# A change to a kernel

A Trainium2 kernel in raw Bass. Each change is traced through the code before it is run; then its result is given, and at the end why.

## The inputs

From the reference program:

~~~python
D_MODEL = 1024
BATCH = 1
SEQ = 256
DEPTH = 1
CTX_LEN = 256
GRID_W = 64
HEAD_DIM = 64
GQA_HEADS = 8
GQA_KV_HEADS = 2
GQA_GROUP = GQA_HEADS // GQA_KV_HEADS
DIFF_HEADS = 4
DIFF_V_DIM = 2 * HEAD_DIM
MIX_WIDTH = GQA_HEADS * HEAD_DIM + DIFF_HEADS * DIFF_V_DIM
A_Q_COLS = GQA_HEADS * HEAD_DIM
A_KV_COLS = GQA_KV_HEADS * HEAD_DIM
B_QK_COLS = DIFF_HEADS * 2 * HEAD_DIM
B_V_COLS = DIFF_HEADS * DIFF_V_DIM
QKV_COLS = A_Q_COLS + 2 * A_KV_COLS + 2 * B_QK_COLS + B_V_COLS
Q_BLOCK = 128
ROPE_THETA = 10000.0
N_EXPERTS = 32
TOP_K = 4
D_FF = D_MODEL
SWIGLU_ALPHA = 1.702
SWIGLU_LIMIT = 7.0
EXPERT_BLOCK = 128
N_MOD = 6
EPS = 1e-6
DEPTH_2 = 2
N_MIXERS = 2
N_RET = (DEPTH_2 + 1) // 2
N_S5 = DEPTH_2 // 2
RET_HEADS = 4
RET_DK = D_MODEL // RET_HEADS
RET_DV = 2 * RET_DK
RET_QK = RET_HEADS * RET_DK
RET_V = RET_HEADS * RET_DV
RET_PROJ = 2 * RET_QK + 2 * RET_V
RET_CHUNK = 128
ROPE_BASE = 10000.0
S5_GROUP = 16
S5_GROUPS = D_MODEL // S5_GROUP
S5_STATE = 64
def setup_inputs(seed=0):
    out = dict(first_inputs(seed))
    for name, value in second_inputs(seed + 1).items():
        if name != "x":
            out[name + "_2"] = value
    return out
def setup_inputs(seed=0):
    import zlib
    import numpy as np
    out = dict(_drawn_inputs(seed))
    spreads = {}
    factors = {'g_attn': 3.538,
     'gqa_q_norm': 8.0,
     'gqa_k_norm': 8.0,
     'b_router': 3.978,
     'b_in': 8.0,
     'b_out': 8.0,
     's5_lam_re_2': 64.0,
     's5_log_dt_2': 16.211,
     's5_b_re_2': 25.743,
     's5_b_im_2': 24.979,
     's5_c_re_2': 23.706,
     's5_c_im_2': 28.024,
     'ffn_conv_b_2': 5.172,
     'final_norm_g_2': 7.944,
     'diff_subln': 3.825,
     's5_lam_im_2': 5.839}
    for name, (base, spread) in spreads.items():
        noise = np.random.default_rng([zlib.crc32(name.encode()), seed]).standard_normal(out[name].shape)
        drawn = base * np.exp(spread * noise) if base else spread * noise
        out[name] = __import__('jax').numpy.asarray(drawn.astype(out[name].dtype))
    for name, factor in factors.items():
        out[name] = (out[name] * factor).astype(out[name].dtype)
    return out
~~~

## The kernel

This version passes the check below. Parts that the changes do not touch are left out, as marked.

~~~python
from contextlib import ExitStack
import numpy as np
import concourse.bass as bass
from concourse import mybir
F32 = mybir.dt.float32
I32 = mybir.dt.int32
U32 = mybir.dt.uint32
ALU = mybir.AluOpType
ACT = mybir.ActivationFunctionType
AX_X = mybir.AxisListType.X
P = 128
T = 256
# ... lines 13 to 23 left out
E = 32
# ... lines 25 to 27 left out
PAIRS = E // 2
MAX_JOBS = T * TOP_K // CAP
# ... lines 30 to 53 left out
RING = 6
# ... lines 55 to 72 left out
for _name, _width in (
    ("ident", P), ("ones", P), ("eps", 1), ("pick", 8), ("head_ones", P), ("rope_perm", P), ("rope_cos", T),
    ("rope_sin", T), ("before", P), ("slots", (BLOCKS + 1) * CAP), ("experts", E),
# ... lines 76 to 82 left out
def constants():
# ... lines 84 to 92 left out
    for d in range(P):
        first = d % 32 < 16
        perm[d + 16 if first else d - 16, d] = -1.0 if first else 1.0
# ... lines 96 to 106 left out
    put("experts", np.broadcast_to(np.arange(E), (P, E)))
# ... lines 108 to 112 left out
    put("eps", np.full((P, 1), EPS))
# ... lines 114 to 154 left out
    chunks, slabs, bank, use = {}, {}, {}, {}
# ... lines 156 to 158 left out
        turn.update(among=banks, next=0)
# ... lines 160 to 257 left out
EARLY_SLABS = 1
MOE_SLABS = 12 * PAIRS - EARLY_SLABS
HELD_EXPERT = (3, 7)
MOE_0 = SLABS_1 - EARLY_SLABS
def slot_at(n):
    return (n + 1) % RING
def places():
    slot, full, freed = {}, {}, {}
    loads = [0] * RING
    for n in range(SLABS_1 + MOE_SLABS):
        loads[slot_at(n)] += 1
        if n < SLABS_1:
            slot[SLAB_KEYS[n]], full[SLAB_KEYS[n]] = slot_at(n), 16 * loads[slot_at(n)]
    for j in HELD_EXPERT:
        loads[slot_at(MOE_0 + j)] -= 1
    queue = [(slot_at(MOE_0 + n), None) for n in range(RING)]
    held = []
    for key in SLAB_KEYS[SLABS_1:]:
# ... lines 276 to 282 left out
        slot[key], full[key] = at, 16 * loads[at]
        queue.append((at, key))
    return slot, full, freed, [at for at, _ in held]
# ... lines 286 to 295 left out
def transformer_blocks_kernel(nc, small, const, xT, cT, pos, w_ada, w_qkv, w_o, w_router, w_in,
# ... lines 297 to 299 left out
    with ctx:
# ... lines 301 to 318 left out
        psum = ctx.enter_context(nc.psum_tensor("psum", [P, 8, BANK], F32))
# ... lines 320 to 478 left out
        ring_full = [sem(f"ring_full{i}") for i in range(RING)]
# ... lines 480 to 520 left out
        held_in = [sem(f"held_expert_in{n}") for n in range(len(HELD_EXPERT))]
# ... lines 522 to 570 left out
        class ExpertSems:
            def __init__(self):
# ... lines 573 to 575 left out
                self.gather_ready = sem("gather_ready")
                self.x_copied = sem("x_copied")
# ... lines 578 to 587 left out
        moe = ExpertSems()
# ... lines 589 to 698 left out
        def _(sp):
# ... lines 700 to 703 left out
            def load_slot(at, src):
                sp.dma_start(in_ring(at, src), src).then_inc(ring_full[at], 16)
            def load(n, src):
                load_slot(slot_at(n), src)
# ... lines 708 to 722 left out
            def load_held(n):
                src = expert_source(2 + HELD_EXPERT[n] % 2, HELD_EXPERT[n] // 2)
                for kk, at, out in held_expert_w[n]:
                    sp.dma_start(out, src[:, kk, at:at + out.shape[1]]).then_inc(held_in[n], 16)
            for q in range(12 - EARLY_SLABS):
# ... lines 728 to 736 left out
                else:
                    sp.wait_ge(moe.rows_done, {6: 1, 7: 1, 8: 2, 9: 3, 10: 3}[q])
                load(SLABS_1 + q, expert_source(j % 2, j // 2))
            def pair_left(i, j):
                if j < 2:
                    sp.wait_ge(moe.product_ready, i * 6 - 2)
                elif j < 4:
                    sp.wait_ge(moe.rows_done, i * 4)
                elif j < 6:
                    sp.wait_ge(moe.product_ready, i * 6)
                else:
                    sp.wait_ge(moe.rows_done, i * 4 + (j // 2 - 2))
            for j in range(12):
                if j == 2:
                    sp.wait_ge(moe.x_ready, 8)
                    load_held(1)
                if j in HELD_EXPERT:
                    continue
                if j - 6 in HELD_EXPERT:
                    sp.wait_ge(moe.rows_done, 4)
                else:
                    pair_left(1, j)
                load(MOE_0 + j, expert_source(2 + j % 2, j // 2))
            with sp.Fori(2, PAIRS) as i:
                for j in range(12):
                    pair_left(i, j)
                    load(MOE_0 + j, expert_source(i * 2 + j % 2, j // 2))
            sp.wait_ge(over_ready, 1)
            n_jobs = sp.value_load(jobs[0:1, MAX_JOBS + 2:MAX_JOBS + 3], min_val=0, max_val=MAX_JOBS)
            def last_pair_left(j):
                if j < 2:
                    sp.wait_ge(moe.product_ready, 6 * PAIRS - 2)
                elif j < 4:
                    sp.wait_ge(moe.rows_done, 4 * PAIRS)
                else:
                    sp.wait_ge(moe.product_ready, 6 * PAIRS)
            def job_left(n, j):
                if j in (3, 5):
                    sp.wait_ge(moe.product_ready, n * 6 + (6 * PAIRS - 6 + j + 1))
                else:
                    sp.wait_ge(moe.rows_done, n * 4 + (4 * PAIRS - 4 + (j + 1 if j < 3 else 4)))
            with sp.If(n_jobs > 0):
                with sp.Fori(0, n_jobs) as i:
                    job = sp.value_load(jobs[0:1, bass.ds(i, 1)], min_val=0, max_val=(BLOCKS - 1) * E)
                    for j in range(6):
# ... lines 782 to 784 left out
                        sp.dma_start(in_ring(slot_at(MOE_0 + j), src), src).then_inc(again_full[j], 16)
            for n, key in enumerate(SLAB_KEYS[SLABS_1:]):
                if n < RING:
                    last_pair_left(n)
                    job_left(n_jobs, n)
# ... lines 790 to 802 left out
        def _(pe):
# ... lines 804 to 812 left out
            def arrived(key):
                pe.wait_ge(ring_full[SLOT[key]], FULL[key])
            def features(key, rhs, per_chunk, k_tiles=KD, m_tiles=4, first=None, within=None):
                arrived(key)
                w = slab(key)
                for m in range(m_tiles):
# ... lines 819 to 824 left out
                    for k in range(k_tiles):
                        if m == 0 and first:
                            first(k)
# ... lines 828 to 886 left out
            features("qa", lambda k: h_all[:, k, T:N_KEYS], 2, first=h_tiles(1), within=lambda: norm(0))
# ... lines 888 to 1013 left out
                if k1 == KD and m % 2:
                    end(ins)
            arrived("wo0")
            for i in range(4):
                copied(pe, ("oa", i))
            for m in range(4):
                wo_tile(0, m, 0, 4)
            for i in range(2):
                pe.wait_ge(qk_square, 3 + i)
                nc.tensor.matmul(psum[:, 4 + i, :], con("ones"), flat(sq[:, 2 * i:2 * i + 2, :]),
                                 start=True, stop=True).then_inc(onorm_ready, 1)
            arrived("wo1")
            for m in range(4):
                wo_tile(1, m, 0, 4)
            for key in GAP_KEYS[:2]:
                modulation_rows(key)
            pe.wait_ge(mix_ready, 1)
            for n in range(2):
                for m in range(4):
                    wo_tile(n, m, 4, KD)
            norm(2)
            for key in GAP_KEYS[2:4]:
                modulation_rows(key)
            begin(("router", 0))
            pe.wait_ge(router_in, 16)
            for k in range(KD):
                q = k % 4
                pe.wait_ge(h_ready, H_BASE[2] + k + 1)
                ins = nc.tensor.matmul(bank(("router", 0))[32 * q:32 * q + 32, 0:T], w_rt[:, k, :], h_moe[:, k, :],
                                       start=(k < 4), stop=(k >= 4))
            end(ins)
            for c in range(4):
                if c == 2:
                    begin(("logits", 0))
                    copied(pe, ("router", 0))
                    for t in range(TT):
                        ins = nc.tensor.matmul(bank(("logits", 0))[:, t * E:t * E + E], gates_t[:, t * P:t * P + P],
                                               eye32, start=True, stop=True)
                    end(ins)
                begin(("htok", c))
                for m in range(4):
                    k = 4 * (c % 2) + m
                    ins = nc.tensor.transpose(bank(("htok", c))[:, m * P:m * P + P],
                                              h_moe[:, k, (c // 2) * P:(c // 2) * P + P], con("ident"))
                end(ins)
            modulation_rows(GAP_KEYS[4])
            begin(("pos", 0))
            pe.wait_ge(mask_ready, 1)
            b = bank(("pos", 0))
            nc.tensor.matmul(b[:, 0:E], con("before"), mask[:, 0, :], start=True, stop=True)
            nc.tensor.matmul(b[:, E:2 * E], con("ones"), mask[:, 0, :], start=True, stop=False)
            nc.tensor.matmul(b[:, E:2 * E], con("before"), mask[:, 1, :], start=False, stop=True)
            nc.tensor.matmul(b[:, 2 * E:3 * E], con("ones"), mask[:, 0, :], start=True, stop=False)
            end(nc.tensor.matmul(b[:, 2 * E:3 * E], con("ones"), mask[:, 1, :], start=False, stop=True))
            begin(("gates", 0))
            pe.wait_ge(mask_ready, 2)
            for t in range(TT):
                ins = nc.tensor.matmul(bank(("gates", 0))[0:E, t * P:t * P + P], gate[:, t, :],
                                       con("ident"), start=True, stop=True)
            end(ins)
            for c in range(4):
                copied(pe, ("htok", c))
            copied(pe, ("pos", 0))
            modulation_cols(5)
            def gather(s, halves, n):
                width = CAP * halves
                pe.wait_ge(s.sel_ready, n)
                for c in range(2):
                    for m in range(4):
                        k = 4 * c + m
                        for t in range(TT):
                            ins = nc.tensor.matmul(psum[:, c, m * P:m * P + width],
                                                   h_tok[:, t, k * P:k * P + P], sel[:, t, 0:width],
                                                   start=(t == 0), stop=(t == TT - 1))
                    ins.then_inc(s.gather_ready, 1)
            def scatter(s, at, free_at, y, g):
                for c in range(4):
                    pe.wait_ge(s.x_free[c % 2], free_at + c // 2)
                    for m in range(2):
                        k = 2 * c + m
# ... lines 1094 to 1100 stand in the diff
                        full(halves * j + e)
                    last = j - j0 == n_slabs - 1
                    order = [(kk, p) for kk in range(k_tiles) for p in banks]
                    if last or halves == 1:
                        order.sort(key=lambda t: t[1])
                    for kk, p in order:
                        k = k_tiles * (j - j0) + kk
                        for e in range(halves):
                            at = CAP * (e if halves == 2 else k % 2)
                            w = tile(halves * j + e, k_tiles, kk, BANK * (p - banks[0]))
                            ins = nc.tensor.matmul(psum[at:at + CAP, p, :], act[:, k, CAP * e:CAP * e + CAP],
                                                   w, start=(k < 3 - halves), stop=(k >= KD - 3 + halves))
                        if last and kk == k_tiles - 1:
                            ins.then_inc(s.product_ready, 1)
                    if not last:
                        ins.then_inc(s.rows_done, 1)
                def up(j):
                    rows(j, x_e, UP_TILES, 4, (0, 1, 2, 3), 0)
                def down(j):
                    rows(j, lin, DOWN_TILES, 2, (4, 5), 4)
                def turn_h(c):
                    pe.wait_ge(s.h_copied, i * 4 + (c + 1))
                    pe.wait_ge(s.x_free[c % 2], i * 4 + (c // 2 + 1))
                    for m in range(4):
                        out, of = psum[:, 6 + c % 2, m * P:m * P + width], h_cat[:, c, m * P:m * P + P]
                        if halves == 2:
                            ins = nc.tensor.transpose(out, of, con("ident"))
# ... lines 1128 to 1139 stand in the diff
                    scatter(s, 4, i * 4 + 3, b_out_sb[0:E, :], gates_t[0:E, :])
                else:
                    pe.wait_ge(s.y_copied, i * 2)
                    scatter(s, 4, i * 4 + 3, y_slot, g_slot)
                for t in range(TT):
                    ins = nc.tensor.transpose(psum[:, 2, t * P:t * P + P], gsel[:, t, :], con("ident"))
                ins.then_inc(s.gates_turned, 1)
                pe.wait_ge(s.act_ready, i + 1)
                down(4)
                pe.wait_ge(s.gates_copied, i + 1)
                down(5)
            def last_scatter(s, n):
                pe.wait_ge(s.y_copied, n * 2)
                scatter(s, 0, n * 4 + 1, y_slot, g_slot)
            gather(moe, 2, 1)
            def tile_in_ring(j, k_tiles, kk, n0):
                return in_rows(slot_at(MOE_0 + j), k_tiles)[:, kk, n0:n0 + BANK]
            def first_full(j):
                if j == 2:
                    pe.wait_ge(early_in, 16)
                else:
                    n = SLABS_1 + j if j < 2 else MOE_0 + j
                    pe.wait_ge(ring_full[slot_at(n)], 16 * (n // RING + 1))
            def first_tile(j, k_tiles, kk, n0):
                if j == 2:
                    return early_w[:, kk, n0:n0 + BANK]
                return in_rows(slot_at(SLABS_1 + j if j < 2 else MOE_0 + j), k_tiles)[:, kk, n0:n0 + BANK]
            def loads_of(j, held):
                n = MOE_0 + j
                return n // RING + 1 - sum(h % RING == j % RING for h in held)
            def second_full(j):
                if j in HELD_EXPERT:
                    n = HELD_EXPERT.index(j)
                    pe.wait_ge(held_in[n], 16 * len(held_expert_w[n]))
                else:
                    held = [h for h in HELD_EXPERT if h < j]
                    pe.wait_ge(ring_full[slot_at(MOE_0 + j)], 32 + 16 * loads_of(j, held))
            def second_tile(j, k_tiles, kk, n0):
                if j not in HELD_EXPERT:
                    return tile_in_ring(j, k_tiles, kk, n0)
                for tile_k, at, w in held_expert_w[HELD_EXPERT.index(j)]:
                    if tile_k == kk and at <= n0 < at + w.shape[1]:
                        return w[:, n0 - at:n0 - at + BANK]
# ... lines 1183 to 1192 stand in the diff
                with pe.Fori(0, n_jobs) as i:
                    experts(moe, 1, i + PAIRS, lambda j: pe.wait_ge(again_full[j], i * 16 + 16), tile_in_ring)
            last_scatter(moe, n_jobs + PAIRS)
            begin(("norm", 3))
            for k in range(KD):
                pe.wait_ge(squares_ready, squares(3, k))
                ins = nc.tensor.matmul(half(("norm", 3), 0), sums_of[:, k, :], sq[:, k, :], start=(k == 0),
                                       stop=(k == KD - 1))
            end(ins)
            for key in MOD_KEYS[24:26]:
                modulation_rows(key)
            features(("rq", 0), lambda k: h2[:, k, :], 2, first=h_tiles(3))
            modulation_cols(6)
            features(("rq", 1), lambda k: h2[:, k, :], 2)
            for s in range(2):
                features(("rk", s), lambda k: h2[:, k, :], 2)
            for s in range(4):
                arrived(("rv", s))
                tokens(("rv", s), lambda k, t: h2[:, k, t * P:t * P + P], TT, BANK)
            for s in range(4):
                features(("rg", s), lambda k: h2[:, k, :], 2)
            pe.wait_ge(ret_qk, 8)
            def rout_tiles(s, k0, k1):
                w = slab(("rout", s))
                for k in range(k0, k1):
                    for m in range(2):
                        ins = nc.tensor.matmul(psum[:, 6 + s, T * m:T * m + T], w[:, k, m * P:m * P + P], rg[:, k, :],
                                               start=(k == 0 and m == 0), stop=(k == 15 and m == 1))
                return ins
            for step in RET_STEPS:
                kind, h = step[0], step[1]
                if kind == "rout":
                    pe.wait_ge(ret_done, RET_HEADS - 1)
                    arrived(step)
                    rout_tiles(h, 0, 12)
                    continue
                if kind == "sums":
                    summed_rows(7, SUMMED_1, len(SUMMED))
                    continue
                if kind == "cols":
                    modulation_cols(step[1])
                    continue
                begin(step)
                if kind == "rs":
                    for m in range(TT):
                        for j in range(2):
                            ins = nc.tensor.matmul(half(step, m)[:, m * P:T], rk[:, 2 * h + j, m * P:m * P + P],
                                                   rq[:, 2 * h + j, m * P:T], start=(j == 0), stop=(j == 1))
                elif kind == "ro":
                    c = step[2]
                    if c == 0:
                        pe.wait_ge(ret_s, h + 1)
                        if h == 0:
                            pe.wait_ge(v_centered, 8)
                    for m in range(2):
                        for t in range(TT):
                            at = h * 512 + (2 * c + m) * P
                            ins = nc.tensor.matmul(half(step, m)[:, t * P:T], rv[:, t, at:at + P],
                                                   rs[:, t * T + t * P:t * T + T], start=(t == 0), stop=(t == 1))
                else:
                    pe.wait_ge(ret_sq, h + 1)
                    for k in range(4):
                        ins = nc.tensor.matmul(half(step, 0), con("ones"), sq[:, k, :],
                                               start=(k == 0), stop=(k == 3))
                end(ins)
            pe.wait_ge(ret_done, RET_HEADS)
            for s in range(EARLY_ROUT):
                rout_tiles(s, 12, 16).then_inc(rout_ready, 1)
            for s in range(EARLY_ROUT, 4):
                features(("rout", s), lambda k: rg[:, k, :], 2, k_tiles=16, m_tiles=2)
            def turn_b():
                pe.wait_ge(s5_b_in, 32)
                ident = con("ident").rearrange("p (q g i) -> p q g i", g=2, i=GROUP)
                for c in range(2):
                    for j in range(8):
                        for g in range(2):
                            ins = nc.tensor.matmul(psum[STATE * g:STATE * g + STATE, 4 + c, 64 * j:64 * j + 64],
                                                   b_in5[:, c, j, :], ident[:, :, g, :], start=True, stop=True)
                ins.then_inc(s5_b_turned, 1)
            def turn_g(part):
# ... lines 1273 to 1290 left out
            def ffn(layer):
# ... lines 1292 to 1299 left out
                for s in range(11):
                    features(("up", layer, s), lambda k: h2[:, k, :], 2,
                             first=h_tiles(5 + 2 * layer) if s == 0 else None)
# ... lines 1303 to 1306 left out
                for s in range(8):
                    features(("down", layer, s), lambda k: val[:, k, :], 1, k_tiles=KF, m_tiles=1,
                             first=(lambda k: pe.wait_ge(act_ready, 11 * layer + k // 2 + 1)) if s == 0 else None)
# ... lines 1310 to 1344 left out
            def s5_features(s, c, first=None):
                key = ("s5in", s)
                begin((key, c))
                for m in range(2):
                    for k in range(KD):
                        if m == 0 and first:
                            first(k)
# ... lines 1352 to 1393 left out
        def _(act):
# ... lines 1395 to 1472 left out
                read_ready(act, key)
                src = bank(key)[:, 0:width]
                if len(out.shape) == 3:
                    src = src.rearrange("p (a b) -> p a b", b=out.shape[2])
                read_done(nc.scalar.activation(out, src, ACT.Copy, scale=scale), key)
            copy(("qa", 0), q_all[:, 0:2, :])
            copy(("qa", 1), q_all[:, 2:4, :])
            copy(("kva", 0), k_all[:, 0, :])
            for key in (("qa", 0), ("qa", 1), ("kva", 0)):
                copied(act, key)
            nc.scalar.activation(sq[:, 0:4, :], q_all[:, 0:4, :], ACT.Square).then_inc(qk_square, 1)
            nc.scalar.activation(flat(sq[:, 4:6, :]), k_all[:, 0, :], ACT.Square).then_inc(qk_square, 1)
            copy(("kva", 1), v_all[:, :, 0:P])
            copy(("qb", 0), q_all[:, 4:6, :])
            copy(("qb", 1), q_all[:, 6:8, :])
            for i in range(4):
                copy(("kb", i), k_all[:, 1 + i, :])
            act.wait_ge(qknorm_ready, 3)
            guesses([(y, psum[:, 4 + i, :]) for i, y in enumerate(QK_RSTD)], HD, qk_guess)
            for i in range(4):
                if i == 3:
                    copy_rows(2)
                copy(("vb", i), v_all[:, i, P:P + BANK])
            def probabilities(u):
                act.wait_ge(max_ready, u + 1)
                if u >= 4:
                    act.wait_ge(pt_written, turn_of(u - 4) + 1)
                nc.scalar.activation(probs[:, u % 4, :], psum[:, 4 + u % 2, :], ACT.Exp,
                                     bias=soft[:, u, 0:1], scale=ATT_SCALE, accum_out=soft[:, u, 1:2]
                                     ).then_inc(probs_ready, 1)
            def copy_turned(t, a):
                n = turns_of(t)[a][0]
                act.wait_ge(pt_written, n + 1)
                if t % 2 == 0:
                    if 4 <= t < 8:
                        read_ready(act, ("oa", t // 2 - 2))
                    elif t >= 8:
                        read_ready(act, ("oa", 2 if t < 12 else 3))
                b = t % 2
                src = psum[:, 6 + n % 2, :].rearrange("p (k t) -> p k t", t=P)
                nc.scalar.activation(turned_at(t, a)[:, :, b * P:b * P + P], src, ACT.Copy).then_inc(pt_ready, 1)
            def copy_values(t):
                if t % 2 and t > 1:
                    i = (t - 3) // 2
                    copy(values_of(i), mix[:, i, :], T)
            probabilities(0)
            probabilities(1)
            for t in range(STEPS):
                copy_values(t)
                for a in range(2):
                    if t + 1 < STEPS:
                        probabilities(2 * t + 2 + a)
                    if a < len(turns_of(t)):
                        copy_turned(t, a)
                for group in groups_ending(ATT_SLABS[t]):
                    copy_rows(group)
            copy_values(STEPS + 1)
            for i in range(2):
                for j in range(2):
                    copied(act, ("ob", 2 * i + j))
                nc.scalar.activation(sq[:, 2 * i:2 * i + 2, :], mix[:, 4 + 2 * i:6 + 2 * i, :], ACT.Square
                                     ).then_inc(qk_square, 1)
            act.wait_ge(onorm_ready, 2)
            guesses([(y, psum[:, 4 + i, :]) for i, y in enumerate(QK_RSTD[:2])], P, qk_guess)
            norm(2)
            apply(2)
            copy(("router", 0), gates_t, T)
            for c in range(4):
                if c == 2:
                    act.wait_ge(top_ready, 1)
                    nc.scalar.activation(top_e[:, :, 0:TOP_K], top_e[:, :, 0:TOP_K], ACT.Exp).then_inc(top_exp, 1)
                copy(("htok", c), h_tok[:, c // 2, BANK * (c % 2):BANK * (c % 2) + BANK])
            copy_rows(5)
            read_ready(act, ("gates", 0))
            read_done(nc.scalar.activation(gates_t[0:E, :], bank(("gates", 0))[0:E, 0:T], ACT.Copy), ("gates", 0))
            def copy_bank(s, out, src, signal):
                nc.scalar.activation(out, src, ACT.Copy).then_inc(signal, 1)
            def gathered(s, halves, base):
                width = CAP * halves
                for c in range(2):
# ... lines 1553 to 1581 stand in the diff
                                 ).then_inc(guess_ln, 1)
            logarithms[guess_ready] += 1
            act.wait_ge(guess_ln, logarithms[guess_ready])
            nc.scalar.activation(rstd[:, 2, :], rstd[:, 2, :], ACT.Exp, scale=-0.5).then_inc(guess_ready, 1)
            scale_and_shift(3)
            copy_rows(6)
            act.wait_ge(angle_ready, 1)
            for n, a in enumerate((cos2, sin2)):
                nc.scalar.activation(a, rot[:, 0, n * T:n * T + T], ACT.Sin).then_inc(sin_ready, 1)
            for s in range(4):
                for t in range(TT):
                    key, n = (("rv", s), t), 2 * s + t
                    v_of_head = rv[:, t, BANK * s:BANK * s + BANK]
                    read_ready(act, key)
                    read_done(nc.scalar.activation(v_of_head, bank(key), ACT.Copy, accum_out=v_mean[:, n:n + 1]), key)
                    copied(act, key)
                    own.link(nc.scalar.activation(v_mean[:, 8 + n:9 + n], v_mean[:, n:n + 1], ACT.Copy,
                                                  scale=-1.0 / BANK))
                    nc.scalar.activation(v_of_head, v_of_head, ACT.Identity, bias=v_mean[:, 8 + n:9 + n]
                                         ).then_inc(v_centered, 1)
                if s == 0:
                    act.wait_ge(s5_dt, 1)
                    nc.scalar.activation(s5[:, 0, :], sml("log_dt"), ACT.Exp).then_inc(s5_exp, 1)
                elif s == 1:
                    act.wait_ge(s5_dt, 2)
                    nc.scalar.activation(s5[:, 1, :], s5[:, 1, :], ACT.Exp).then_inc(s5_exp, 1)
                elif s == 2:
                    act.wait_ge(s5_angle, 1)
                    for n in range(2):
                        nc.scalar.activation(s5[:, 4 + n, :], s5[:, 2 + n, :], ACT.Sin).then_inc(s5_exp, 1)
            for s in range(4):
                for c in range(2):
                    key = (("rg", s), c)
                    read_ready(act, key)
                    n = 2 * s + c
                    if n == 0:
                        act.wait_ge(ret_qk, 8)
                    if n >= 2:
                        act.wait_ge(ret_gate, n - 1)
                    nc.scalar.activation(rot[:, n % 2, :], bank(key), ACT.Tanh, scale=0.5).then_inc(ret_tanh, 1)
            nc.scalar.preload_act_table_set(LN_AND_EXP)
            act.wait_ge(ret_gate, 8)
            for step in RET_STEPS:
                kind, h = step[0], step[1]
                if kind == "sums":
                    copy_rows(7)
                elif kind == "ro":
                    c = step[2]
                    if c == 0 and h:
                        read_ready(act, ("rvar", h - 1))
                    if c == 0 and h >= 2:
                        act.wait_ge(ret_done, h - 1)
                    read_ready(act, step)
                    ins = nc.scalar.activation(flat(sq[:, 2 * c:2 * c + 2, :]), bank(step), ACT.Square)
                    if c == 1:
                        ins.then_inc(ret_sq, 1)
                    copy(step, ro_of[h % 2][:, 2 * c:2 * c + 2, :])
                elif kind == "rvar":
                    guess(step, rstd[:, 3 * (h % 2), :], T, 512, ret_guess)
            def copy_g(part):
                act.wait_ge(s5_g_turned, part + 1)
                for n in range(4):
                    at = PART * part + 2 * n
                    ins = nc.scalar.activation(s5_g[:, at:at + 2].rearrange("p u c n -> p (u c n)"),
                                               psum[:, 4 + n, :], ACT.Copy)
                ins.then_inc(s5_g_copied, 1)
            def copy_k():
                act.wait_ge(s5_zeroed, 1)
                act.wait_ge(s5_k_summed, 1)
                for q in range(4):
                    src = flat(psum[32 * q:32 * q + 32, 4:6, :]).rearrange("p (j n) -> p j n", n=P)
                    for lag in range(LAG):
                        ins = nc.scalar.activation(s5_k[32 * lag:32 * lag + 32, q:S5_PAIRS:4, 32 * lag:P],
                                                   src[:, :, 0:P - 32 * lag], ACT.Copy)
                ins.then_inc(s5_k_copied, 1)
            def ffn(layer):
                norm(5 + 2 * layer)
                apply(5 + 2 * layer)
                if layer == 0:
                    act.wait_ge(s5_b_turned, 1)
# ... lines 1662 to 1750 left out
        def _(dve):
# ... lines 1752 to 1793 left out
            def sum_modulation(n0, n1):
                for n in range(n0, n1):
                    key, out = SUMMED[n], summed_in(n)
                    dve.wait_ge(ring_full[SLOT[key]], FULL[key])
# ... lines 1798 to 1968 left out
            own.link(V.tensor_tensor(onehot[0], con("experts").unsqueeze(1).unsqueeze(1).to_broadcast(shape),
# ... lines 1970 to 1993 left out
            def select(s, halves, experts_of, b):
                for h in range(halves):
# ... lines 1996 to 1999 left out
            def add_scattered(s, base, first):
                for c in range(4):
                    dve.wait_ge(s.x_ready, base + (c + 1))
                    y, scattered = y_moe[:, 2 * c:2 * c + 2, :], two(psum[:, 6 + c % 2, :])
                    if first:
# ... lines 2005 to 2008 left out
            def experts(s, halves, i, experts_of, b, next_experts, next_b, first=False):
                width = CAP * halves
                step = Steps(dve, s.step, i * 9)
                dve.wait_ge(s.rows_done, i * 4 + 1)
                for h in range(2):
                    e = one(experts_of[h % halves])
                    for t in range(TT):
                        step.mark(V.tensor_scalar(gsel[:, t, CAP * h:CAP * h + CAP], block_slots(b),
                                                  slot_of[:, t, e], gate[:, t, e], ALU.is_equal, ALU.mult))
                for h in range(2):
                    ins = V.tensor_copy(bias[:, h, :], sml("b_in").rearrange("p (e k) -> p e k", k=16)
                                        [:, one(experts_of[h % halves]), :].rearrange("p a k -> p (a k)"))
                    step.mark(ins)
                dve.wait_ge(s.step, step.base + step.n)
                select(s, halves, next_experts, next_b)
                for c in range(4):
                    dve.wait_ge(s.x_ready, i * 8 + (c + 1))
                    dst = (glu if c < 2 else lin)[:, 4 * (c % 2):4 * (c % 2) + 4, 0:width]
                    src = psum[:, 6 + c % 2, :].rearrange("p (a b) -> p a b", b=P)[:, :, 0:width]
                    bb = bias[:, 0:halves, 4 * c:4 * c + 4].rearrange("p e k -> p k e")
                    V.tensor_tensor(dst.rearrange("p k (e n) -> p k e n", n=CAP),
                                    src.rearrange("p k (e n) -> p k e n", n=CAP),
                                    bb.unsqueeze(3).to_broadcast([P, 4, halves, CAP]), ALU.add
                                    ).then_inc(s.x_free[c % 2], 1)
                    if c % 2 == 0:
                        continue
                    for bank_free in s.x_free:
                        dve.wait_ge(bank_free, i * 4 + (c // 2 + 2))
                    if c == 1:
                        V.tensor_scalar(glu[:, :, 0:width], glu[:, :, 0:width], LIMIT, None, ALU.min
                                        ).then_inc(s.glu_ready, 1)
                t_e, g_e, l_e = tanh_e[:, :, 0:width], glu[:, :, 0:width], lin[:, :, 0:width]
                step.link(V.tensor_scalar(l_e, l_e, LIMIT, -LIMIT, ALU.min, ALU.max))
                step.link(V.tensor_scalar(l_e, l_e, 0.5, 0.5, ALU.mult, ALU.add))
                dve.wait_ge(s.tanh_ready, i + 1)
                step.link(V.scalar_tensor_tensor(out=t_e, in0=t_e, scalar=1.0, in1=g_e, op0=ALU.add, op1=ALU.mult))
                V.tensor_tensor(l_e, l_e, t_e, ALU.mult).then_inc(s.act_ready, 1)
                add_scattered(s, i * 8 + 4, first)
                assert step.n == 9
# ... lines 2048 to 2067 left out
            select(moe, 2, (0, 1), 0)
# ... lines 2069 to 2071 left out
            for c in range(2):
                dve.sem_inc(moe.x_free[c], 1)
            experts(moe, 2, 0, (0, 1), 0, (2, 3), 0, first=True)
            with dve.Fori(1, PAIRS - 1) as i:
                experts(moe, 2, i, (i * 2, i * 2 + 1), 0, (i * 2 + 2, i * 2 + 3), 0)
# ... lines 2077 to 2101 left out
            experts(moe, 2, PAIRS - 1, (E - 2, E - 1), 0, *job_at(0))
            n_jobs = dve.value_load(jobs[0:1, MAX_JOBS + 2:MAX_JOBS + 3], min_val=0, max_val=MAX_JOBS)
            with dve.If(n_jobs > 0):
                with dve.Fori(0, n_jobs) as i:
                    experts(moe, 1, i + PAIRS, *job_at(i), *job_at(i + 1))
            last_scattered(moe, n_jobs + PAIRS)
# ... lines 2108 to 2583 left out
~~~

## The check

Each version is built for the chip and then run in the instruction-level simulator with its race detector on. The run must end, and the outputs must be finite and agree with the reference within bounds. A version can fail by a data race, a semaphore race, a deadlock, NaN or inf, wrong values, a read of memory that it has not written, or a refusal by the build. The simulator fills memory that was never written with NaN and refuses most reads of bytes that still belong to an earlier tile.

## Change 1, to the kernel above

~~~diff
--- before.py
+++ after.py
@@ -1094,7 +1094,7 @@
                         ins = nc.tensor.matmul(psum[:, 6 + c % 2, m * T:m * T + T], y[:, k * P:k * P + P], g,
                                                start=True, stop=True)
                     ins.then_inc(s.x_ready, 1)
-            def experts(s, halves, i, full, tile, first=False):
+            def experts(s, halves, i, full, tile, first=False, last_pair=False):
                 width = CAP * halves
                 def rows(j, act, k_tiles, n_slabs, banks, j0):
                     for e in range(halves):
@@ -1128,12 +1128,16 @@
                         else:
                             ins = nc.tensor.matmul(out, of, con("fold"), start=True, stop=True)
                     ins.then_inc(s.x_ready, 1)
-                pe.wait_ge(s.x_copied, i * 2 + 2)
+                if halves == 1:
+                    gather(s, halves, i + 1)
                 for j in range(4):
+                    if j % 2 == 0:
+                        pe.wait_ge(s.x_copied, i * 2 + (j // 2 + 1))
                     up(j)
                 for c in range(4):
                     turn_h(c)
-                gather(s, halves, i + 2)
+                if halves == 2 and not last_pair:
+                    gather(s, halves, i + 2)
                 if first:
                     pe.wait_ge(bout_in, 16)
                     copied(pe, ("gates", 0))
@@ -1183,10 +1187,11 @@
             copied(pe, ("cols", 5))
             experts(moe, 2, 0, first_full, first_tile, first=True)
             experts(moe, 2, 1, second_full, second_tile)
-            with pe.Fori(2, PAIRS) as i:
-                def full(j):
-                    pe.wait_ge(ring_full[slot_at(MOE_0 + j)], i * 32 + 16 * loads_of(j, HELD_EXPERT))
-                experts(moe, 2, i, full, tile_in_ring)
+            def pair_full(i):
+                return lambda j: pe.wait_ge(ring_full[slot_at(MOE_0 + j)], i * 32 + 16 * loads_of(j, HELD_EXPERT))
+            with pe.Fori(2, PAIRS - 1) as i:
+                experts(moe, 2, i, pair_full(i), tile_in_ring)
+            experts(moe, 2, PAIRS - 1, pair_full(PAIRS - 1), tile_in_ring, last_pair=True)
             pe.wait_ge(over_ready, 1)
             n_jobs = pe.value_load(jobs[0:1, MAX_JOBS + 2:MAX_JOBS + 3], min_val=0, max_val=MAX_JOBS)
             with pe.If(n_jobs > 0):
@@ -1553,29 +1558,33 @@
                     act.wait_ge(s.gather_ready, base + (c + 1))
                     copy_bank(s, x_e[:, 4 * c:4 * c + 4, 0:width],
                               psum[:, c, :].rearrange("p (a b) -> p a b", b=P)[:, :, 0:width], s.x_copied)
-            def experts(s, halves, i):
+            def experts(s, halves, i, last_pair=False):
                 width = CAP * halves
+                if halves == 1:
+                    gathered(s, halves, i * 2)
                 for c in range(4):
                     act.wait_ge(s.product_ready, i * 6 + (c + 1))
                     copy_bank(s, h_cat[:, c, :], psum[:, c, :], s.h_copied)
                 act.wait_ge(s.glu_ready, i + 1)
                 nc.scalar.activation(tanh_e[:, :, 0:width], glu[:, :, 0:width], ACT.Tanh, scale=ALPHA / 2
                                      ).then_inc(s.tanh_ready, 1)
-                gathered(s, halves, i * 2 + 2)
+                if halves == 2 and not last_pair:
+                    gathered(s, halves, i * 2 + 2)
                 act.wait_ge(s.gates_turned, i + 1)
                 copy_bank(s, g_slot, psum[:, 2, 0:T], s.gates_copied)
                 for c in range(2):
                     act.wait_ge(s.product_ready, i * 6 + (4 + c + 1))
                     copy_bank(s, y_slot[:, BANK * c:BANK * c + BANK], psum[:, 4 + c, :], s.y_copied)
             gathered(moe, 2, 0)
-            with act.Fori(0, PAIRS) as i:
+            with act.Fori(0, PAIRS - 1) as i:
                 experts(moe, 2, i)
+            experts(moe, 2, PAIRS - 1, last_pair=True)
             act.wait_ge(over_ready, 1)
             n_jobs = act.value_load(jobs[0:1, MAX_JOBS + 2:MAX_JOBS + 3], min_val=0, max_val=MAX_JOBS)
             with act.If(n_jobs > 0):
                 with act.Fori(0, n_jobs) as i:
                     experts(moe, 1, i + PAIRS)
-            act.wait_ge(moe.x_copied, n_jobs * 2 + (2 * PAIRS + 2))
+            act.wait_ge(moe.x_copied, n_jobs * 2 + 2 * PAIRS)
             norm(3)
             read_ready(act, ("norm", 3))
             nc.scalar.activation(rstd[:, 2, :], half(("norm", 3), 0), ACT.Ln, scale=1.0 / D, bias=norm_eps
~~~

### Trace

1. The diff, hunk by hunk.
 - PE `experts` gains `last_pair`.
 - PE body: the opening wait `x_copied >= i*2+2` goes. Jobs (`halves == 1`) now run `gather(s, halves, i + 1)` first, in PSUM banks 0 and 1. The waits become `x_copied >= i*2+1` before `up(0)` and `i*2+2` before `up(2)`. The later `gather(i + 2)` stays only for pairs other than the last.
 - PE callers: the loop becomes `Fori(2, PAIRS - 1)` plus one unrolled call for pair 15, with `pair_full` over `ring_full`.
 - ACT `experts`: jobs call `gathered(s, halves, i * 2)` first; pairs keep `gathered(i*2+2)` except the last.
 - ACT callers: `Fori(0, PAIRS - 1)`, pair 15 unrolled, and the final `x_copied` wait is `n_jobs*2 + 2*PAIRS`.

2. Do the gather counts still agree? PAIRS = 16. The prologue gather raises `gather_ready` to 2. Pairs 0 to 14 add 2 each, giving 32 after pair 14, and pair 15 adds none. Job 0 has i = 16: ACT waits for `gather_ready` 33 and 34, and PE produces 33 and 34 in its opening gather. `x_copied` goes 2, ..., 32, then 33 and 34 in job 0, where PE waits for 33 before `up(0)` and 34 before `up(2)`. The final wait is 32 + 2*n_jobs, which is exactly the total. With n_jobs = 0 it is 32, met by pair 14's gather. Counts agree.

3. Can the moved gather deadlock against DVE? Job i waits for `sel_ready >= i+1`. The initial select is number 1 and `experts` i on DVE issues select i+2, so number 17 comes from pair 15. That select follows `dve.wait_ge(s.rows_done, i * 4 + 1)` = 61, which PE posts after pair 15's `up(0)`. PE reaches that point with only `x_copied >= 31`. Job 0's gather needs 17, already issued by DVE without needing job 0. No cycle.

4. Is `sel` overwritten while a gather still reads it? In job i = 16, select 18 waits for `rows_done >= 65`. PE posts it on the last matmul of `up(0)`, issued after gather 17, and matmuls complete in program order (the Trainium skill, "TensorE: Matmul & The Clock Gate"). The gather has therefore read `sel`. The width is now CAP for job 0, so only `sel[:, t, 0:CAP]` is read, and that half is the one a job consumes.

5. Does the early start read `x_e` too soon? The four `up` slabs cover KD = 8, and `k = k_tiles * (j - j0) + kk`, so j = 0, 1 reads k = 0 to 3 and j = 2, 3 reads k = 4 to 7. `gathered` writes `x_e[:, 4*c:4*c+4, ...]`: c = 0 raises `x_copied` to i*2+1, and c = 1 to i*2+2. The operand reads match the split waits.

6. What about the banks that `up` writes? `up(j)` calls `rows(j, x_e, UP_TILES, 4, (0, 1, 2, 3), 0)`, so even `up(0)` writes `psum[at:at + CAP, p, :]` for p = 0, 1, 2, 3. The gather's c = 1 output lies in `psum[:, 1, ...]`, which ACT reads with `psum[:, c, :]` at c = 1. That read finishes at `x_copied = i*2+2`. The removed wait held every `up` write until both copies were done; the new first wait covers only bank 0's copy.

7. Run pair 0. PE: `gather(moe, 2, 1)` raises `gather_ready` to 1, then 2. ACT: `gathered(moe, 2, 0)` copies bank 0, posts `x_copied` 1, then copies bank 1 and posts 2. PE then passes `copied(pe, ("cols", 5))`. Nothing printed on ACT between that `gathered` call and the loop copies "cols", so this wait is not shown to follow ACT's bank 1 read. `first_full(0)` and `first_full(1)` wait on weight DMAs only. `x_copied >= 1` holds when the first copy ends, exactly as ACT turns to bank 1. `up(0)` in order (kk 0, p 0), (kk 0, p 1) writes bank 1 with `start=(k < 1)`. No wait stands between that write and ACT's read.

8. Is the same true of pairs 1 to 15? Take i = 1. Its gather was issued in pair 0, before `pe.wait_ge(s.gates_copied, i + 1)`. ACT issues both gathered copies before the `g_slot` copy that posts `gates_copied`, and the ACT queue is strict FIFO. PE waits for `gates_copied` 1 before `down(5)`, thus bank 1's copy is over by then. The pair path is shielded by that older wait.

9. Run job 0, i = 16. PE: gather into banks 0 and 1; `x_copied >= 33`; `full` waits on `again_full[0]` = 16, a DMA; then `up(0)` writes banks 0 to 3. ACT: copies bank 0 (33), then reads bank 1 (34). Here the gather stands directly before `up(0)`, so the `gates_copied` wait of step 8 gives nothing. Every job has the same open pair: PE write of bank 1 against ACT read of bank 1, on all quadrants, since `at` is 0 or CAP and each covers 64 partitions. Later jobs repeat it at `x_copied` 35 and 36.

10. Does anything in `rows` close it? The only waits inside are `full(halves * j + e)`. `h_copied` is waited for in `turn_h`, after all four `up` calls. `x_free` belongs to banks 6 and 7. The suspicion stands. The Trainium skill, in "PSUM — Partial Sum Buffer", says TensorE writing and ScalarE reading one bank and quadrant together raises a collision, and that the guard is by bank and quadrant, not by address.

11. Remaining places. Bank 2 still holds a gate transpose until `gates_copied >= i+1`, waited for before `down(5)`, so the next `up` is safe there. Banks 0 and 1 are free for the job gather since the previous `turn_h` waited for `h_copied` up to 4 of that trip. `pair_full(15)` waits for 480 plus `16 * loads_of`, the same formula as in the loop. No new tile or illegal operand appears.

12. Ranking. Counts, operand reads and loop splits hold. The fault is the bank 1 overlap: it is unordered in pair 0, before any job, and again in each job. Depending on timing it also corrupts k = 4 to 7 of the gathered input, but an unordered access pair is what a race detector should report first. The forecast is a data race on PSUM bank 1.

Verdict before the run: it fails with a data race (chance of passing: 4 in 100).

### Result

The version failed with a data race.

~~~text
PsumBankConflict: PSUM bank conflict (core 0): Activation READ(psum) and the earlier PE WRITE(psum) both use PSUM bank 1, partitions 0-31, and nothing orders them: the earlier instruction is PE instruction #642 and engine Activation is only synchronized with PE instructions through #639.
Prior Instruction I-1416 :  PE Matmult out=[dt.float32@psum_set+512:[[4096, 64], [1, 512]]] in=[dt.float32@ring_set+8704:[[24576, 128], [1, 512]], dt.float32@arena_set+6144:[[17040, 128], [1, 64]]] start_tensor_calc=True stop_tensor_calc=False tile_size=(128, 64) tile_position=(0, 0) 
Current Instruction I-5127 : ACT Activation wait:S[gather_ready]>=2 out=[dt.float32@arena_set+6656:[[17040, 128], [1, 512]]] in=[dt.float32@psum_set+512:[[4096, 128], [1, 512]], 0, 1, 0] func=ActivationFunctionType.Copy  update:S[x_copied]++1
~~~

## Trying a fix

Steps 6 and 7 found this: Matmult I-1416 is pair 0's `up(0)` writing bank 1, unordered with Activation I-5127, the c = 1 gathered copy waiting for `gather_ready` 2. A repair must wait for both copies before any `up` write, in pairs and jobs alike.

~~~diff
--- before.py
+++ after.py
@@ -1131,7 +1131,6 @@
                 if halves == 1:
                     gather(s, halves, i + 1)
+                pe.wait_ge(s.x_copied, i * 2 + 2)
                 for j in range(4):
-                    if j % 2 == 0:
-                        pe.wait_ge(s.x_copied, i * 2 + (j // 2 + 1))
                     up(j)
                 for c in range(4):
~~~

`x_copied >= i*2+2` now precedes every write to banks 0 to 3, covering pair 0, later pairs and jobs. A job's gather comes before the wait, and ACT copies it first, so no cycle arises: job 0 waits for 34, which its own copies supply. Counts otherwise stay as traced, and the moved gather remains. The remaining risk is a second fault in the job gather or the unrolled pair 15 that the early stop hid; none shows in the printed lines. Chance of passing: 91 in 100.

The patched version passed the check.

The pass confirms that waiting for both copies before the first `up` write removes the reported race. It cures the fault and keeps the job gather where the change put it, but gives up the split wait, so no `up` starts between the two copies. "precedes every write to banks 0 to 3" is too wide: a job's gather writes banks 0 and 1 before that wait. "A repair must wait for both copies before any `up` write, in pairs and jobs alike" is too strict: of the writes of `up(0)` and `up(1)`, only those to bank 1 need the second copy, and in pairs 1 to 15 the `gates_copied` wait of step 8 already puts them after it. The patched version was not run on a chip.

## Why change 1 failed

The rule is in the Trainium skill's "PSUM — Partial Sum Buffer": TensorE and ScalarE must not meet in one bank and quadrant. Before the change, one opening wait for both gathered copies kept every `up` write behind ACT's reads. A chip may raise a collision, or ACT may copy products as gathered inputs k = 4 to 7. The chip case was not run.

The trace in hindsight. The forecast was right, and by the real cause. Step 6 decided it, and step 7 reached the very pair that the run reported. Recounted: `x_copied` 32 after pair 14, 33 and 34 in job 0, select 17 behind `rows_done` 61, and 480 in `pair_full(15)` all hold. Step 7 left open whether `copied(pe, ("cols", 5))` gave an order; the result settles that it gave none. The job race of steps 9 and 10 was not run to a report; the patched version's full wait, after the job's gather, removes it too.

To carry over. When one wait for several PSUM copies is split so that matmuls start sooner, check the banks those matmuls write as well as the operand slices they read; each write must be ordered, by that wait or by another, after every copy still reading the same bank in the same 32-partition quadrant.
